# A change to a kernel

A Trainium2 kernel in Tile. Each change is traced through the code before it is run; then its result is given, and at the end why.

## The inputs

From the reference program:

~~~python
D_MODEL = 2048
BATCH = 1
SEQ = 512
DEPTH = 1
CHUNK = 64
Q_BLOCK = 128
SB_HEADS = 8
SB_HEAD_DIM = 128
SB_WIDTH = SB_HEADS * SB_HEAD_DIM
SGU_GROUPS = 8
SGU_GROUP_DIM = 128
SGU_WIDTH = SGU_GROUPS * SGU_GROUP_DIM
SGU_LEN = 128
D_FF = 4 * D_MODEL
IN_COLS = 3 * SB_WIDTH + 2 * SGU_WIDTH + 2 * D_MODEL
EPS = 1e-6
kernel_name = "hybrid_stickbreak_sgu_block"
_drawn_inputs = setup_inputs
def setup_inputs(seed: int = 0) -> dict:
    key = jax.random.key(seed)
    ks = jax.random.split(key, 16)
    f32 = jnp.float32
    nrm = lambda k, shape, s: jax.random.normal(k, shape, f32) * s
    return {
        "x": nrm(ks[0], (BATCH, SEQ, D_MODEL), 1.0),
        "g_mix": 1.0 + nrm(ks[1], (DEPTH, D_MODEL), 0.05),
        "w_in": nrm(ks[2], (DEPTH, D_MODEL, IN_COLS), D_MODEL ** -0.5),
        "g_q": 1.0 + nrm(ks[3], (DEPTH, SB_HEADS, SB_HEAD_DIM), 0.05),
        "g_k": 1.0 + nrm(ks[4], (DEPTH, SB_HEADS, SB_HEAD_DIM), 0.05),
        "sgu_ln_g": 1.0 + nrm(ks[5], (DEPTH, SGU_WIDTH), 0.05),
        "sgu_ln_b": nrm(ks[6], (DEPTH, SGU_WIDTH), 0.02),
        "w_spatial": nrm(ks[7], (DEPTH, SGU_GROUPS, SGU_LEN, SGU_LEN), SGU_LEN ** -0.5),
        "b_spatial": 1.0 + nrm(ks[8], (DEPTH, SGU_GROUPS, SGU_LEN), 0.05),
        "w_oa": nrm(ks[9], (DEPTH, SB_WIDTH, D_MODEL), SB_WIDTH ** -0.5),
        "w_ob": nrm(ks[10], (DEPTH, SGU_WIDTH, D_MODEL), SGU_WIDTH ** -0.5),
        "w_out": nrm(ks[11], (DEPTH, D_MODEL, D_MODEL), D_MODEL ** -0.5),
        "g_ff": 1.0 + nrm(ks[12], (DEPTH, D_MODEL), 0.05),
        "w_ff1": nrm(ks[13], (DEPTH, D_MODEL, D_FF), D_MODEL ** -0.5),
        "w_ff2": nrm(ks[14], (DEPTH, D_FF, D_MODEL), D_FF ** -0.5),
    }
def setup_inputs(seed=0):
    import zlib
    import numpy as np
    out = dict(_drawn_inputs(seed))
    spreads = {}
    factors = {'g_q': 7.947, 'g_k': 7.617, 'sgu_ln_g': 3.799, 'sgu_ln_b': 8.0, 'b_spatial': 3.626}
    for name, (base, spread) in spreads.items():
        noise = np.random.default_rng([zlib.crc32(name.encode()), seed]).standard_normal(out[name].shape)
        drawn = base * np.exp(spread * noise) if base else spread * noise
        out[name] = __import__('jax').numpy.asarray(drawn.astype(out[name].dtype))
    for name, factor in factors.items():
        out[name] = (out[name] * factor).astype(out[name].dtype)
    return out
~~~

## The kernel

This version passes the check below.

~~~python
from contextlib import ExitStack
import concourse.bass as bass
import concourse.tile as tile
from concourse import mybir
from concourse.masks import make_identity
from concourse._compat import with_exitstack
F32 = mybir.dt.float32
F32R = mybir.dt.float32r
AF = mybir.ActivationFunctionType
ALU = mybir.AluOpType
AX = mybir.AxisListType
P = 128
D = 2048
S = 512
NTB = S // P
KT = D // P
HEADS = 8
SBW = 1024
SGW = 1024
GROUPS = 8
DFF = 4 * D
EPS = 1e-6
CK = 2
W = 512
@with_exitstack
def tile_hybrid_layer(ctx: ExitStack, tc: tile.TileContext, x, g_mix, w_in, g_q, g_k, ln_g, ln_b,
                      w_sp, b_sp, w_oa, w_ob, w_out, g_ff, w_ff1, w_ff2, out):
    nc = tc.nc
    const = ctx.enter_context(tc.tile_pool(name="const", bufs=1))
    wpool = ctx.enter_context(tc.tile_pool(name="wpool", bufs=3))
    small = ctx.enter_context(tc.tile_pool(name="small", bufs=8))
    slots = ctx.enter_context(tc.tile_pool(name="slots", bufs=80))
    ps_acc = ctx.enter_context(tc.tile_pool(name="ps_acc", bufs=6, space=bass.MemoryType.PSUM))
    ps_aux = ctx.enter_context(tc.tile_pool(name="ps_aux", bufs=2, space=bass.MemoryType.PSUM))
    def slot(name, dt=F32):
        return slots.tile([P, 512], dt, name=name, tag="slot")
    def acc(name):
        return ps_acc.tile([P, 512], F32, name=name, tag="acc")
    def aux(name):
        return ps_aux.tile([P, 512], F32, name=name, tag="aux")
    def tiny(n, name):
        return small.tile([P, n], F32, name=name, tag=f"tiny{n}")
    def f32(ap):
        return ap.bitcast(F32)
    def mm3(o, lh, rh, start, stop):
        nc.tensor.matmul(o, lhsT=lh[0], rhs=rh[0], start=start, stop=False)
        nc.tensor.matmul(o, lhsT=lh[0], rhs=rh[1], start=False, stop=False)
        nc.tensor.matmul(o, lhsT=lh[1], rhs=rh[0], start=False, stop=stop)
    state = {"load": None}
    def weight(wap, kt, c0):
        raw = wpool.tile([P, CK, W], F32, name="w_raw", tag="w_raw")
        state["load"] = nc.sync.dma_start(
            out=raw, in_=wap[kt * P:(kt + CK) * P, c0:c0 + W].rearrange("(k p) c -> p k c", p=P))
        hi = wpool.tile([P, CK, W], F32R, name="w_hi", tag="w_hi")
        nc.scalar.copy(out=hi, in_=raw)
        lo = wpool.tile([P, CK, W], F32R, name="w_lo", tag="w_lo")
        nc.vector.tensor_tensor(out=lo, in0=raw, in1=f32(hi), op=ALU.subtract)
        return hi, lo
    def split(src, name, scale=None):
        hi, lo = slot(name + "_hi", F32R), slot(name + "_lo", F32R)
        split_to(hi, lo, src, scale)
        return hi, lo
    def split_to(hi, lo, src, scale=None):
        if scale is None:
            nc.scalar.copy(out=hi, in_=src)
            nc.vector.tensor_tensor(out=lo, in0=src, in1=f32(hi), op=ALU.subtract)
        else:
            nc.scalar.activation(out=hi, in_=src, func=AF.Copy, scale=scale)
            nc.vector.scalar_tensor_tensor(out=lo, in0=src, scalar=scale, in1=f32(hi),
                                           op0=ALU.mult, op1=ALU.subtract)
    def by_token(wap, c0, lhs, nk, evac, name):
        o = [acc(name) for _ in range(NTB)]
        for kt in range(0, nk, CK):
            hi, lo = weight(wap, kt, c0)
            for tb in range(NTB):
                for k in range(CK):
                    a = [part[:, tb * P:(tb + 1) * P] for part in lhs(kt + k)]
                    mm3(o[tb], a, (hi[:, k, :], lo[:, k, :]), kt + k == 0, kt + k == nk - 1)
        for tb in range(NTB):
            evac(tb, o[tb])
    def by_column(wap, c0, rhs, nk, evac, name):
        o = [acc(name) for _ in range(W // P)]
        for kt in range(0, nk, CK):
            hi, lo = weight(wap, kt, c0)
            for c in range(W // P):
                for k in range(CK):
                    a = [part[:, k, c * P:(c + 1) * P] for part in (hi, lo)]
                    mm3(o[c], a, rhs(kt + k), kt + k == 0, kt + k == nk - 1)
        for c in range(W // P):
            evac(c, o[c])
    ident = const.tile([P, P], F32, name="ident")
    make_identity(nc, ident)
    ones = const.tile([P, P], F32, name="ones")
    nc.gpsimd.memset(ones, 1.0)
    past = const.tile([P, P], F32, name="past")
    nc.gpsimd.memset(past, 1.0)
    nc.gpsimd.affine_select(out=past, in_=past, compare_op=ALU.is_gt, fill=0.0, base=0,
                            pattern=[[-1, P]], channel_multiplier=1)
    later = const.tile([P, S], F32, name="later")
    nc.gpsimd.memset(later, 0.0)
    nc.gpsimd.affine_select(out=later[:, S - P:], in_=later[:, S - P:], compare_op=ALU.is_gt,
                            fill=1.0, base=0, pattern=[[-1, P]], channel_multiplier=1)
    mhalf = const.tile([P, 4], F32, name="mhalf")
    nc.gpsimd.memset(mhalf, -0.5)
    def rsqrt(ms, n, name):
        r = tiny(n, name)
        nc.gpsimd.tensor_tensor(out=r, in0=ms, in1=mhalf[:, :n], op=ALU.pow)
        return r
    xq = {}
    def load_x(q):
        for tb in range(NTB):
            t = slot("xq")
            nc.sync.dma_start(out=t, in_=x[tb * P:(tb + 1) * P, q * 512:(q + 1) * 512])
            xq[tb, q] = t
    load_x(0)
    gains = const.tile([48, P], F32, name="gains")
    nc.sync.dma_start(out=gains[0:16, :], in_=g_mix.rearrange("o (k p) -> (o k) p", p=P))
    nc.sync.dma_start(out=gains[16:32, :], in_=g_ff.rearrange("o (k p) -> (o k) p", p=P))
    nc.sync.dma_start(out=gains[32:40, :], in_=g_q[0])
    nc.sync.dma_start(out=gains[40:48, :], in_=g_k[0])
    gp = aux("gp")
    nc.tensor.transpose(out=gp[:, :48], in_=gains, identity=ident[:48, :48])
    gT = const.tile([P, 48], F32, name="gT")
    nc.vector.tensor_copy(out=gT, in_=gp[:, :48])
    for q in range(1, 4):
        load_x(q)
    hT = []
    for kt in range(KT):
        t = aux("xT")
        for tb in range(NTB):
            c = (kt % 4) * P
            nc.tensor.transpose(out=t[:, tb * P:(tb + 1) * P], in_=xq[tb, kt // 4][:, c:c + P],
                                identity=ident)
        hT.append(split(t, "hT", gT[:, kt:kt + 1]))
    hT_of = lambda k: hT[k]
    ss = const.tile([P, NTB, 4], F32, name="ss")
    for q in range(4):
        for tb in range(NTB):
            sq = slot("sq")
            nc.scalar.activation(out=sq, in_=xq[tb, q], func=AF.Square,
                                 accum_out=ss[:, tb, q:q + 1])
    ms = tiny(4, "ms")
    nc.vector.tensor_reduce(out=ms, in_=ss, axis=AX.X, op=ALU.add)
    nc.vector.tensor_scalar(out=ms, in0=ms, scalar1=1.0 / D, scalar2=EPS, op0=ALU.mult, op1=ALU.add)
    rstd = const.tile([P, NTB], F32, name="rstd")
    nc.gpsimd.tensor_tensor(out=rstd, in0=ms, in1=mhalf, op=ALU.pow)
    rp = aux("rp")
    for tb in range(NTB):
        dg = slot("dg")
        nc.vector.tensor_scalar(out=dg[:, :P], in0=ident, scalar1=rstd[:, tb:tb + 1], scalar2=None,
                                op0=ALU.mult)
        nc.tensor.matmul(rp[:, tb * P:(tb + 1) * P], lhsT=ones, rhs=dg[:, :P], start=True, stop=True)
    rstd_b = const.tile([P, S], F32, name="rstd_b")
    nc.vector.tensor_copy(out=rstd_b, in_=rp)
    win = w_in[0]
    oT = []
    for half in range(2):
        def heads_of(c0, g0, name):
            n = []
            def evac(tb, o):
                raw = slot(name + "_raw")
                nc.scalar.activation(out=raw, in_=o, func=AF.Copy, scale=rstd[:, tb:tb + 1])
                sq = slot("sq")
                nc.gpsimd.tensor_tensor(out=sq, in0=raw, in1=raw, op=ALU.mult)
                m = tiny(4, "m")
                nc.vector.tensor_reduce(out=m, in_=sq.rearrange("p (h d) -> p h d", d=P), axis=AX.X,
                                        op=ALU.add)
                nc.vector.tensor_scalar(out=m, in0=m, scalar1=1.0 / P, scalar2=EPS, op0=ALU.mult,
                                        op1=ALU.add)
                r = rsqrt(m, 4, "r")
                nq = slot(name + "_n")
                nc.vector.tensor_tensor(out=nq.rearrange("p (h d) -> p h d", d=P),
                                        in0=raw.rearrange("p (h d) -> p h d", d=P),
                                        in1=r.unsqueeze(2).to_broadcast([P, 4, P]), op=ALU.mult)
                n.append(nq)
            by_token(win, c0 + half * W, hT_of, KT, evac, name)
            parts = []
            for h in range(4):
                t = aux(name + "T")
                for tb in range(NTB):
                    nc.tensor.transpose(out=t[:, tb * P:(tb + 1) * P], in_=n[tb][:, h * P:(h + 1) * P],
                                        identity=ident)
                g = g0 + half * 4 + h
                parts.append(split(t, name + "T", gT[:, g:g + 1]))
            return parts
        qT = heads_of(0, 32, "q")
        kT = heads_of(SBW, 40, "k")
        v = []
        by_token(win, 2 * SBW + half * W, hT_of, KT,
                 lambda tb, o, v=v: v.append(split(o, "v", rstd[:, tb:tb + 1])), "v")
        scale = float(P) ** -0.5
        for h in range(4):
            a = []
            for tb in range(NTB):
                n = (tb + 1) * P
                z = aux("z")
                mm3(z[:, :n], [q[:, tb * P:n] for q in qT[h]], [k[:, :n] for k in kT[h]], True, True)
                beta, keep = slot("beta"), slot("keep")
                nc.scalar.activation(out=beta[:, :n], in_=z[:, :n], func=AF.Sigmoid, scale=scale)
                nc.scalar.activation(out=keep[:, :n], in_=z[:, :n], func=AF.Sigmoid, scale=-scale)
                rest = small.tile([P, S + 1], F32, name="rest", tag="rest", bufs=2)
                nc.gpsimd.memset(rest[:, n:n + 1], 1.0)
                nc.vector.tensor_tensor_scan(out=rest[:, :n][:, ::-1], data0=keep[:, :n][:, ::-1],
                                             data1=later[:, S - n:][:, ::-1], initial=1.0,
                                             op0=ALU.mult, op1=ALU.max)
                nc.gpsimd.tensor_tensor(out=beta[:, n - P:n], in0=beta[:, n - P:n], in1=past,
                                        op=ALU.mult)
                at = slot("a")
                nc.vector.tensor_tensor(out=at[:, :n], in0=beta[:, :n], in1=rest[:, 1:n + 1],
                                        op=ALU.mult)
                a.append(at)
            aT = []
            for sb in range(NTB):
                t = aux("aT")
                for tb in range(sb, NTB):
                    nc.tensor.transpose(out=t[:, tb * P:(tb + 1) * P], in_=a[tb][:, sb * P:(sb + 1) * P],
                                        identity=ident)
                hi, lo = slot("aT_hi", F32R), slot("aT_lo", F32R)
                split_to(hi[:, sb * P:], lo[:, sb * P:], t[:, sb * P:])
                aT.append((hi, lo))
            o = aux("o")
            for sb in range(NTB):
                mm3(o[:, sb * P:], [p[:, h * P:(h + 1) * P] for p in v[sb]],
                    [p[:, sb * P:] for p in aT[sb]], sb == 0, sb == NTB - 1)
            oT.append(split(o, "oT"))
    def gate(c0, name):
        g = []
        def evac(c, o):
            s = slot(name)
            nc.vector.tensor_tensor(out=s, in0=o, in1=rstd_b, op=ALU.mult)
            nc.scalar.activation(out=s, in_=s, func=AF.Sigmoid)
            g.append(s)
        by_column(win, c0, hT_of, KT, evac, name)
        return g
    GA = 3 * SBW + 2 * SGW
    merged_a = []
    for j in range(D // W):
        g = gate(GA + j * W, "ga")
        def evac_a(c, o):
            m = slot("merged_a")
            nc.vector.tensor_tensor(out=m, in0=o, in1=g[c], op=ALU.mult)
            merged_a.append(m)
        by_column(w_oa[0], j * W, lambda k: oT[k], SBW // P, evac_a, "ya")
    vg = {}
    VS = 3 * SBW + SGW
    for half in range(2):
        def evac_v(tb, o):
            t = slot("vg")
            nc.scalar.activation(out=t, in_=o, func=AF.Gelu, scale=rstd[:, tb:tb + 1])
            vg[tb, half] = t
        by_token(win, VS + half * W, hT_of, KT, evac_v, "vg")
    ref = state["load"]
    lng, lnb = [], []
    with tc.issue_after(ref.ins):
        for half in range(2):
            for src, dst, nm in ((ln_g, lng, "lng"), (ln_b, lnb, "lnb")):
                t = slot(nm)
                nc.sync.dma_start(out=t, in_=src[:, half * W:(half + 1) * W].to_broadcast([P, W]))
                dst.append(t)
    vn = {}
    for tb in range(NTB):
        st = tiny(12, "st")
        for half in range(2):
            nc.vector.bn_stats(out=st[:, half * 6:half * 6 + 6], in_=vg[tb, half])
        mv = tiny(2, "mv")
        nc.vector.bn_aggr(out=mv, in_=st)
        ve = tiny(1, "ve")
        nc.vector.tensor_scalar(out=ve, in0=mv[:, 1:2], scalar1=EPS, scalar2=None, op0=ALU.add)
        r = rsqrt(ve, 1, "r")
        for half in range(2):
            t = vg[tb, half]
            y = slot("y")
            nc.vector.tensor_scalar(out=y, in0=t, scalar1=mv[:, 0:1], scalar2=r, op0=ALU.subtract,
                                    op1=ALU.mult)
            nc.gpsimd.tensor_tensor(out=y, in0=y, in1=lng[half], op=ALU.mult)
            nc.gpsimd.tensor_tensor(out=y, in0=y, in1=lnb[half], op=ALU.add)
            vn[tb, half] = split(y, "vn")
    u = []
    for half in range(2):
        def evac_u(c, o):
            t = slot("u")
            nc.vector.tensor_tensor(out=t, in0=o, in1=rstd_b, op=ALU.mult)
            nc.scalar.activation(out=t, in_=t, func=AF.Gelu)
            u.append(t)
        by_column(win, 3 * SBW + half * W, hT_of, KT, evac_u, "u")
    wsT = []
    with tc.issue_after(ref.ins):
        ws, bs = [], []
        for half in range(2):
            t = slot("ws")
            nc.sync.dma_start(out=t.rearrange("p (g j) -> p g j", g=4),
                              in_=w_sp[0, half * 4:half * 4 + 4].rearrange("g i j -> i g j"))
            ws.append(t)
            t = slot("bs")
            nc.sync.dma_start(out=t, in_=b_sp.rearrange("o g i -> o (g i)")[:, half * W:(half + 1) * W]
                              .to_broadcast([P, W]))
            bs.append(t)
    for half in range(2):
        t = aux("wsT")
        for g in range(4):
            nc.tensor.transpose(out=t[:, g * P:(g + 1) * P], in_=ws[half][:, g * P:(g + 1) * P],
                                identity=ident)
        m = slot("wsm")
        nc.vector.tensor_copy(out=m[:64, :], in_=t[:64, :])
        m3 = m.rearrange("p (g i) -> p g i", g=4)
        nc.vector.memset(m3[64:, :, :64], 0.0)
        nc.vector.tensor_copy(out=m3[64:, :, 64:], in_=t.rearrange("p (g i) -> p g i", g=4)[64:, :, 64:])
        wsT.append(split(m, "wsT"))
    sT = []
    for g in range(GROUPS):
        half, c = g // 4, (g % 4) * P
        o = aux("mix")
        for tb in range(NTB):
            mm3(o[:, tb * P:(tb + 1) * P], [p[:, c:c + P] for p in vn[tb, half]],
                [p[:, c:c + P] for p in wsT[half]], True, True)
        t = slot("smix")
        nc.vector.tensor_tensor(out=t.rearrange("p (b i) -> p b i", b=NTB),
                                in0=o.rearrange("p (b i) -> p b i", b=NTB),
                                in1=bs[half][:, c:c + P].unsqueeze(1).to_broadcast([P, NTB, P]),
                                op=ALU.add)
        nc.gpsimd.tensor_tensor(out=t, in0=t, in1=u[g], op=ALU.mult)
        sT.append(split(t, "sT"))
    mT = []
    for j in range(D // W):
        g = gate(GA + D + j * W, "gb")
        def evac_b(c, o):
            m = slot("merged")
            nc.vector.tensor_tensor(out=m, in0=o, in1=g[c], op=ALU.mult)
            nc.gpsimd.tensor_tensor(out=m, in0=m, in1=merged_a[j * 4 + c], op=ALU.add)
            mT.append(split(m, "mT"))
        by_column(w_ob[0], j * W, lambda k: sT[k], SGW // P, evac_b, "yb")
    x2 = {}
    h2T = []
    ss2 = const.tile([P, NTB, 4], F32, name="ss2")
    for j in range(D // W):
        def evac_x(tb, o):
            t = x2[tb, j]
            nc.vector.tensor_tensor(out=t, in0=o, in1=t, op=ALU.add)
            sq = slot("sq")
            nc.scalar.activation(out=sq, in_=t, func=AF.Square, accum_out=ss2[:, tb, j:j + 1])
        ref = state["load"]
        with tc.issue_after(ref.ins):
            for tb in range(NTB):
                t = slot("x2")
                nc.sync.dma_start(out=t, in_=x[tb * P:(tb + 1) * P, j * W:(j + 1) * W])
                x2[tb, j] = t
        by_token(w_out[0], j * W, lambda k: mT[k], KT, evac_x, "xo")
        for c in range(4):
            t = aux("x2T")
            for tb in range(NTB):
                nc.tensor.transpose(out=t[:, tb * P:(tb + 1) * P], in_=x2[tb, j][:, c * P:(c + 1) * P],
                                    identity=ident)
            k = 16 + j * 4 + c
            h2T.append(split(t, "h2T", gT[:, k:k + 1]))
    ms2 = tiny(4, "ms2")
    nc.vector.tensor_reduce(out=ms2, in_=ss2, axis=AX.X, op=ALU.add)
    nc.vector.tensor_scalar(out=ms2, in0=ms2, scalar1=1.0 / D, scalar2=EPS, op0=ALU.mult, op1=ALU.add)
    rr = const.tile([P, NTB], F32, name="rr")
    nc.vector.reciprocal(out=rr, in_=ms2)
    NF = 2
    for f in range(DFF // (NF * W)):
        act = []
        def evac_f(c, o):
            t = slot("relu")
            nc.scalar.activation(out=t, in_=o, func=AF.Relu)
            nc.vector.tensor_tensor(out=t, in0=t, in1=t, op=ALU.mult)
            act.append(split(t, "act"))
        for i in range(NF):
            by_column(w_ff1[0], (f * NF + i) * W, lambda k: h2T[k], KT, evac_f, "f1")
        for j in range(D // W):
            def evac_y(tb, o):
                t = x2[tb, j]
                nc.vector.scalar_tensor_tensor(out=t, in0=o, scalar=rr[:, tb:tb + 1], in1=t,
                                               op0=ALU.mult, op1=ALU.add)
                if f == DFF // (NF * W) - 1:
                    nc.sync.dma_start(out=out[tb * P:(tb + 1) * P, j * W:(j + 1) * W], in_=t)
            by_token(w_ff2[0][f * NF * W:(f + 1) * NF * W, :], j * W, lambda k: act[k], NF * W // P,
                     evac_y, "f2")
_INS = ["x", "g_mix", "w_in", "g_q", "g_k", "sgu_ln_g", "sgu_ln_b", "w_spatial", "b_spatial",
        "w_oa", "w_ob", "w_out", "g_ff", "w_ff1", "w_ff2"]
def kernel(**inputs):
    import numpy as np
    import concourse.bacc as bacc
    from concourse.bass_utils import run_bass_kernel_spmd as run
    nc = bacc.Bacc("TRN2", target_bir_lowering=False, num_devices=1)
    arrays, args = {}, {}
    for name in _INS:
        a = np.ascontiguousarray(inputs[name])
        arrays[f"in_{name}_dram"] = a
        args[name] = nc.dram_tensor(f"in_{name}_dram", a.shape, mybir.dt.from_np(a.dtype),
                                    kind="ExternalInput").ap()
    out = nc.dram_tensor("out_0_dram", (S, D), F32, kind="ExternalOutput").ap()
    args["x"] = args["x"][0]
    with tile.TileContext(nc) as tc:
        tile_hybrid_layer(tc, *[args[n] for n in _INS], out)
    r = run(nc, [arrays], core_ids=[0])
    return r.results[0]["out_0_dram"].reshape(1, S, D)
~~~

## The check

Each version is built for the chip and then run in the instruction-level simulator with its race detector on. The run must end, and the outputs must be finite and agree with the reference within bounds. A version can fail by a data race, a semaphore race, a deadlock, NaN or inf, wrong values, a read of memory that it has not written, or a refusal by the build. The simulator fills memory that was never written with NaN and refuses most reads of bytes that still belong to an earlier tile. Tile gives a tile its slot at its first write; tiles of one tag take their slots in the order in which the code first writes them, while other ready work may be reordered; a deadlock over slots is found when the kernel is built.

## Change 1, to the kernel above

~~~diff
--- before.py
+++ after.py
@@ -1,3 +1,4 @@
+import collections
 from contextlib import ExitStack
 import concourse.bass as bass
 import concourse.tile as tile
@@ -30,8 +31,8 @@
     wpool = ctx.enter_context(tc.tile_pool(name="wpool", bufs=3))
     small = ctx.enter_context(tc.tile_pool(name="small", bufs=8))
     slots = ctx.enter_context(tc.tile_pool(name="slots", bufs=80))
-    ps_acc = ctx.enter_context(tc.tile_pool(name="ps_acc", bufs=6, space=bass.MemoryType.PSUM))
-    ps_aux = ctx.enter_context(tc.tile_pool(name="ps_aux", bufs=2, space=bass.MemoryType.PSUM))
+    ps_acc = ctx.enter_context(tc.tile_pool(name="ps_acc", bufs=5, space=bass.MemoryType.PSUM))
+    ps_aux = ctx.enter_context(tc.tile_pool(name="ps_aux", bufs=3, space=bass.MemoryType.PSUM))
     def slot(name, dt=F32):
         return slots.tile([P, 512], dt, name=name, tag="slot")
     def acc(name):
@@ -47,13 +48,20 @@
         nc.tensor.matmul(o, lhsT=lh[0], rhs=rh[1], start=False, stop=False)
         nc.tensor.matmul(o, lhsT=lh[1], rhs=rh[0], start=False, stop=stop)
     state = {"load": None}
+    behind = collections.deque()
+    def step():
+        if behind:
+            behind.popleft()()
+    def flush():
+        while behind:
+            step()
     def weight(wap, kt, c0):
-        raw = wpool.tile([P, CK, W], F32, name="w_raw", tag="w_raw")
+        raw = wpool.tile([P, CK, W], F32, name="w_raw", tag="w_raw", bufs=3)
         state["load"] = nc.sync.dma_start(
             out=raw, in_=wap[kt * P:(kt + CK) * P, c0:c0 + W].rearrange("(k p) c -> p k c", p=P))
-        hi = wpool.tile([P, CK, W], F32R, name="w_hi", tag="w_hi")
+        hi = wpool.tile([P, CK, W], F32R, name="w_hi", tag="w_hi", bufs=3)
         nc.scalar.copy(out=hi, in_=raw)
-        lo = wpool.tile([P, CK, W], F32R, name="w_lo", tag="w_lo")
+        lo = wpool.tile([P, CK, W], F32R, name="w_lo", tag="w_lo", bufs=3)
         nc.vector.tensor_tensor(out=lo, in0=raw, in1=f32(hi), op=ALU.subtract)
         return hi, lo
     def split(src, name, scale=None):
@@ -76,6 +84,7 @@
                 for k in range(CK):
                     a = [part[:, tb * P:(tb + 1) * P] for part in lhs(kt + k)]
                     mm3(o[tb], a, (hi[:, k, :], lo[:, k, :]), kt + k == 0, kt + k == nk - 1)
+            step()
         for tb in range(NTB):
             evac(tb, o[tb])
     def by_column(wap, c0, rhs, nk, evac, name):
@@ -86,6 +95,7 @@
                 for k in range(CK):
                     a = [part[:, k, c * P:(c + 1) * P] for part in (hi, lo)]
                     mm3(o[c], a, rhs(kt + k), kt + k == 0, kt + k == nk - 1)
+            step()
         for c in range(W // P):
             evac(c, o[c])
     ident = const.tile([P, P], F32, name="ident")
@@ -96,9 +106,9 @@
     nc.gpsimd.memset(past, 1.0)
     nc.gpsimd.affine_select(out=past, in_=past, compare_op=ALU.is_gt, fill=0.0, base=0,
                             pattern=[[-1, P]], channel_multiplier=1)
-    later = const.tile([P, S], F32, name="later")
+    later = const.tile([P, P], F32, name="later")
     nc.gpsimd.memset(later, 0.0)
-    nc.gpsimd.affine_select(out=later[:, S - P:], in_=later[:, S - P:], compare_op=ALU.is_gt,
+    nc.gpsimd.affine_select(out=later, in_=later, compare_op=ALU.is_gt,
                             fill=1.0, base=0, pattern=[[-1, P]], channel_multiplier=1)
     mhalf = const.tile([P, 4], F32, name="mhalf")
     nc.gpsimd.memset(mhalf, -0.5)
@@ -122,107 +132,126 @@
     nc.tensor.transpose(out=gp[:, :48], in_=gains, identity=ident[:48, :48])
     gT = const.tile([P, 48], F32, name="gT")
     nc.vector.tensor_copy(out=gT, in_=gp[:, :48])
-    for q in range(1, 4):
-        load_x(q)
     hT = []
-    for kt in range(KT):
-        t = aux("xT")
+    def load_h(q):
+        for kt in range(4 * q, 4 * q + 4):
+            t = aux("xT")
+            for tb in range(NTB):
+                c = (kt % 4) * P
+                nc.tensor.transpose(out=t[:, tb * P:(tb + 1) * P], in_=xq[tb, q][:, c:c + P],
+                                    identity=ident)
+            hT.append(split(t, "hT", gT[:, kt:kt + 1]))
+    def hT_of(k):
+        if k == len(hT):
+            load_h(k // 4)
+        return hT[k]
+    ss = const.tile([P, NTB, 4], F32, name="ss")
+    rstd = const.tile([P, NTB], F32, name="rstd")
+    rstd_b = const.tile([P, S], F32, name="rstd_b")
+    def scale_of_x():
+        for q in range(4):
+            for tb in range(NTB):
+                sq = slot("sq")
+                nc.scalar.activation(out=sq, in_=xq[tb, q], func=AF.Square,
+                                     accum_out=ss[:, tb, q:q + 1])
+        ms = tiny(4, "ms")
+        nc.vector.tensor_reduce(out=ms, in_=ss, axis=AX.X, op=ALU.add)
+        nc.vector.tensor_scalar(out=ms, in0=ms, scalar1=1.0 / D, scalar2=EPS, op0=ALU.mult, op1=ALU.add)
+        nc.gpsimd.tensor_tensor(out=rstd, in0=ms, in1=mhalf, op=ALU.pow)
+        rp = aux("rp")
         for tb in range(NTB):
-            c = (kt % 4) * P
-            nc.tensor.transpose(out=t[:, tb * P:(tb + 1) * P], in_=xq[tb, kt // 4][:, c:c + P],
-                                identity=ident)
-        hT.append(split(t, "hT", gT[:, kt:kt + 1]))
-    hT_of = lambda k: hT[k]
-    ss = const.tile([P, NTB, 4], F32, name="ss")
-    for q in range(4):
-        for tb in range(NTB):
+            dg = slot("dg")
+            nc.vector.tensor_scalar(out=dg[:, :P], in0=ident, scalar1=rstd[:, tb:tb + 1], scalar2=None,
+                                    op0=ALU.mult)
+            nc.tensor.matmul(rp[:, tb * P:(tb + 1) * P], lhsT=ones, rhs=dg[:, :P], start=True, stop=True)
+        nc.vector.tensor_copy(out=rstd_b, in_=rp)
+    behind.extend([lambda: load_x(1), lambda: None, lambda: load_x(2), lambda: None,
+                   lambda: load_x(3), lambda: None, scale_of_x])
+    win = w_in[0]
+    oT = [None] * HEADS
+    scale = float(P) ** -0.5
+    def heads_of(c0, g0, half, name):
+        n, parts = [], []
+        def evac(tb, o):
+            raw = slot(name + "_raw")
+            nc.scalar.activation(out=raw, in_=o, func=AF.Copy, scale=rstd[:, tb:tb + 1])
             sq = slot("sq")
-            nc.scalar.activation(out=sq, in_=xq[tb, q], func=AF.Square,
-                                 accum_out=ss[:, tb, q:q + 1])
-    ms = tiny(4, "ms")
-    nc.vector.tensor_reduce(out=ms, in_=ss, axis=AX.X, op=ALU.add)
-    nc.vector.tensor_scalar(out=ms, in0=ms, scalar1=1.0 / D, scalar2=EPS, op0=ALU.mult, op1=ALU.add)
-    rstd = const.tile([P, NTB], F32, name="rstd")
-    nc.gpsimd.tensor_tensor(out=rstd, in0=ms, in1=mhalf, op=ALU.pow)
-    rp = aux("rp")
-    for tb in range(NTB):
-        dg = slot("dg")
-        nc.vector.tensor_scalar(out=dg[:, :P], in0=ident, scalar1=rstd[:, tb:tb + 1], scalar2=None,
-                                op0=ALU.mult)
-        nc.tensor.matmul(rp[:, tb * P:(tb + 1) * P], lhsT=ones, rhs=dg[:, :P], start=True, stop=True)
-    rstd_b = const.tile([P, S], F32, name="rstd_b")
-    nc.vector.tensor_copy(out=rstd_b, in_=rp)
-    win = w_in[0]
-    oT = []
+            nc.gpsimd.tensor_tensor(out=sq, in0=raw, in1=raw, op=ALU.mult)
+            m = tiny(4, "m")
+            nc.vector.tensor_reduce(out=m, in_=sq.rearrange("p (h d) -> p h d", d=P), axis=AX.X,
+                                    op=ALU.add)
+            nc.vector.tensor_scalar(out=m, in0=m, scalar1=1.0 / P, scalar2=EPS, op0=ALU.mult,
+                                    op1=ALU.add)
+            r = rsqrt(m, 4, "r")
+            raw3 = raw.rearrange("p (h d) -> p h d", d=P)
+            nc.vector.tensor_tensor(out=raw3, in0=raw3, in1=r.unsqueeze(2).to_broadcast([P, 4, P]),
+                                    op=ALU.mult)
+            n.append(raw)
+        by_token(win, c0 + half * W, hT_of, KT, evac, name)
+        def head(h):
+            t = aux(name + "T")
+            for tb in range(NTB):
+                nc.tensor.transpose(out=t[:, tb * P:(tb + 1) * P], in_=n[tb][:, h * P:(h + 1) * P],
+                                    identity=ident)
+            g = g0 + half * 4 + h
+            parts.append(split(t, name + "T", gT[:, g:g + 1]))
+        behind.extend([lambda h=h: head(h) for h in range(4)])
+        return parts
+    def attention(half, qT, kT, v):
+        a, aT = {}, {}
+        def weights(h):
+            room = {0: ("a", 384), 1: ("b", 0), 2: ("a", 0), 3: ("c", 0)}
+            beta = {k: slot("beta") for k in "abc"}
+            for tb in (3, 2, 1, 0):
+                n = (tb + 1) * P
+                key, c = room[tb]
+                z = aux("z")
+                mm3(z[:, :n], [q[:, tb * P:n] for q in qT[h]], [k[:, :n] for k in kT[h]], True, True)
+                b = beta[key][:, c:c + n]
+                keep = slot("keep")
+                nc.scalar.activation(out=keep[:, :n], in_=z[:, :n], func=AF.Sigmoid, scale=-scale)
+                nc.scalar.activation(out=b, in_=z[:, :n], func=AF.Sigmoid, scale=scale)
+                nc.vector.tensor_tensor(out=keep[:, n - P:n], in0=keep[:, n - P:n], in1=later, op=ALU.max)
+                rest = small.tile([P, S + 1], F32, name="rest", tag="rest", bufs=2)
+                nc.gpsimd.memset(rest[:, n:n + 1], 1.0)
+                nc.vector.tensor_tensor_scan(out=rest[:, :n][:, ::-1], data0=keep[:, :n][:, ::-1],
+                                             data1=keep[:, :n][:, ::-1], initial=1.0,
+                                             op0=ALU.mult, op1=ALU.min)
+                nc.gpsimd.tensor_tensor(out=b[:, n - P:], in0=b[:, n - P:], in1=past, op=ALU.mult)
+                nc.vector.tensor_tensor(out=b, in0=b, in1=rest[:, 1:n + 1], op=ALU.mult)
+                a[h, tb] = b
+        def turn(h):
+            hi = {k: slot("aT_hi", F32R) for k in "abc"}
+            lo = {k: slot("aT_lo", F32R) for k in "abc"}
+            for sb in range(NTB):
+                t = aux("aT")
+                for tb in range(sb, NTB):
+                    nc.tensor.transpose(out=t[:, tb * P:(tb + 1) * P],
+                                        in_=a[h, tb][:, sb * P:(sb + 1) * P], identity=ident)
+                key, c = {0: ("a", 0), 1: ("b", 0), 2: ("c", 0), 3: ("b", 384)}[sb]
+                n = S - sb * P
+                parts = hi[key][:, c:c + n], lo[key][:, c:c + n]
+                split_to(*parts, t[:, sb * P:])
+                aT[h, sb] = parts
+        def product(h):
+            o = aux("o")
+            for sb in range(NTB):
+                mm3(o[:, sb * P:], [p[:, h * P:(h + 1) * P] for p in v[sb]], aT[h, sb],
+                    sb == 0, sb == NTB - 1)
+            oT[half * 4 + h] = split(o, "oT")
+        steps = []
+        for h in range(4):
+            steps.append([lambda h=h: weights(h)])
+            steps.append(([lambda h=h: product(h - 1)] if h else []) + [lambda h=h: turn(h)])
+        steps.append([lambda: product(3)])
+        return [lambda fs=fs: [f() for f in fs] for fs in steps]
     for half in range(2):
-        def heads_of(c0, g0, name):
-            n = []
-            def evac(tb, o):
-                raw = slot(name + "_raw")
-                nc.scalar.activation(out=raw, in_=o, func=AF.Copy, scale=rstd[:, tb:tb + 1])
-                sq = slot("sq")
-                nc.gpsimd.tensor_tensor(out=sq, in0=raw, in1=raw, op=ALU.mult)
-                m = tiny(4, "m")
-                nc.vector.tensor_reduce(out=m, in_=sq.rearrange("p (h d) -> p h d", d=P), axis=AX.X,
-                                        op=ALU.add)
-                nc.vector.tensor_scalar(out=m, in0=m, scalar1=1.0 / P, scalar2=EPS, op0=ALU.mult,
-                                        op1=ALU.add)
-                r = rsqrt(m, 4, "r")
-                nq = slot(name + "_n")
-                nc.vector.tensor_tensor(out=nq.rearrange("p (h d) -> p h d", d=P),
-                                        in0=raw.rearrange("p (h d) -> p h d", d=P),
-                                        in1=r.unsqueeze(2).to_broadcast([P, 4, P]), op=ALU.mult)
-                n.append(nq)
-            by_token(win, c0 + half * W, hT_of, KT, evac, name)
-            parts = []
-            for h in range(4):
-                t = aux(name + "T")
-                for tb in range(NTB):
-                    nc.tensor.transpose(out=t[:, tb * P:(tb + 1) * P], in_=n[tb][:, h * P:(h + 1) * P],
-                                        identity=ident)
-                g = g0 + half * 4 + h
-                parts.append(split(t, name + "T", gT[:, g:g + 1]))
-            return parts
-        qT = heads_of(0, 32, "q")
-        kT = heads_of(SBW, 40, "k")
+        qT = heads_of(0, 32, half, "q")
+        kT = heads_of(SBW, 40, half, "k")
         v = []
         by_token(win, 2 * SBW + half * W, hT_of, KT,
                  lambda tb, o, v=v: v.append(split(o, "v", rstd[:, tb:tb + 1])), "v")
-        scale = float(P) ** -0.5
-        for h in range(4):
-            a = []
-            for tb in range(NTB):
-                n = (tb + 1) * P
-                z = aux("z")
-                mm3(z[:, :n], [q[:, tb * P:n] for q in qT[h]], [k[:, :n] for k in kT[h]], True, True)
-                beta, keep = slot("beta"), slot("keep")
-                nc.scalar.activation(out=beta[:, :n], in_=z[:, :n], func=AF.Sigmoid, scale=scale)
-                nc.scalar.activation(out=keep[:, :n], in_=z[:, :n], func=AF.Sigmoid, scale=-scale)
-                rest = small.tile([P, S + 1], F32, name="rest", tag="rest", bufs=2)
-                nc.gpsimd.memset(rest[:, n:n + 1], 1.0)
-                nc.vector.tensor_tensor_scan(out=rest[:, :n][:, ::-1], data0=keep[:, :n][:, ::-1],
-                                             data1=later[:, S - n:][:, ::-1], initial=1.0,
-                                             op0=ALU.mult, op1=ALU.max)
-                nc.gpsimd.tensor_tensor(out=beta[:, n - P:n], in0=beta[:, n - P:n], in1=past,
-                                        op=ALU.mult)
-                at = slot("a")
-                nc.vector.tensor_tensor(out=at[:, :n], in0=beta[:, :n], in1=rest[:, 1:n + 1],
-                                        op=ALU.mult)
-                a.append(at)
-            aT = []
-            for sb in range(NTB):
-                t = aux("aT")
-                for tb in range(sb, NTB):
-                    nc.tensor.transpose(out=t[:, tb * P:(tb + 1) * P], in_=a[tb][:, sb * P:(sb + 1) * P],
-                                        identity=ident)
-                hi, lo = slot("aT_hi", F32R), slot("aT_lo", F32R)
-                split_to(hi[:, sb * P:], lo[:, sb * P:], t[:, sb * P:])
-                aT.append((hi, lo))
-            o = aux("o")
-            for sb in range(NTB):
-                mm3(o[:, sb * P:], [p[:, h * P:(h + 1) * P] for p in v[sb]],
-                    [p[:, sb * P:] for p in aT[sb]], sb == 0, sb == NTB - 1)
-            oT.append(split(o, "oT"))
+        behind.extend(attention(half, qT, kT, v))
     def gate(c0, name):
         g = []
         def evac(c, o):
@@ -234,8 +263,10 @@
         return g
     GA = 3 * SBW + 2 * SGW
     merged_a = []
+    ga = [gate(GA, "ga"), gate(GA + W, "ga")]
+    flush()
     for j in range(D // W):
-        g = gate(GA + j * W, "ga")
+        g = ga[j] if j < 2 else gate(GA + j * W, "ga")
         def evac_a(c, o):
             m = slot("merged_a")
             nc.vector.tensor_tensor(out=m, in0=o, in1=g[c], op=ALU.mult)
@@ -258,7 +289,7 @@
                 nc.sync.dma_start(out=t, in_=src[:, half * W:(half + 1) * W].to_broadcast([P, W]))
                 dst.append(t)
     vn = {}
-    for tb in range(NTB):
+    def normed(tb):
         st = tiny(12, "st")
         for half in range(2):
             nc.vector.bn_stats(out=st[:, half * 6:half * 6 + 6], in_=vg[tb, half])
@@ -275,6 +306,7 @@
             nc.gpsimd.tensor_tensor(out=y, in0=y, in1=lng[half], op=ALU.mult)
             nc.gpsimd.tensor_tensor(out=y, in0=y, in1=lnb[half], op=ALU.add)
             vn[tb, half] = split(y, "vn")
+    behind.extend([lambda tb=tb: normed(tb) for tb in range(NTB)])
     u = []
     for half in range(2):
         def evac_u(c, o):
@@ -295,7 +327,7 @@
             nc.sync.dma_start(out=t, in_=b_sp.rearrange("o g i -> o (g i)")[:, half * W:(half + 1) * W]
                               .to_broadcast([P, W]))
             bs.append(t)
-    for half in range(2):
+    def spatial(half):
         t = aux("wsT")
         for g in range(4):
             nc.tensor.transpose(out=t[:, g * P:(g + 1) * P], in_=ws[half][:, g * P:(g + 1) * P],
@@ -304,10 +336,11 @@
         nc.vector.tensor_copy(out=m[:64, :], in_=t[:64, :])
         m3 = m.rearrange("p (g i) -> p g i", g=4)
         nc.vector.memset(m3[64:, :, :64], 0.0)
-        nc.vector.tensor_copy(out=m3[64:, :, 64:], in_=t.rearrange("p (g i) -> p g i", g=4)[64:, :, 64:])
+        nc.vector.tensor_copy(out=m3[64:, :, 64:],
+                              in_=t.rearrange("p (g i) -> p g i", g=4)[64:, :, 64:])
         wsT.append(split(m, "wsT"))
     sT = []
-    for g in range(GROUPS):
+    def mixed(g):
         half, c = g // 4, (g % 4) * P
         o = aux("mix")
         for tb in range(NTB):
@@ -320,9 +353,14 @@
                                 op=ALU.add)
         nc.gpsimd.tensor_tensor(out=t, in0=t, in1=u[g], op=ALU.mult)
         sT.append(split(t, "sT"))
+    flush()
+    spatial(0)
+    spatial(1)
+    behind.extend([lambda g=g: mixed(g) for g in range(GROUPS)])
     mT = []
     for j in range(D // W):
         g = gate(GA + D + j * W, "gb")
+        flush()
         def evac_b(c, o):
             m = slot("merged")
             nc.vector.tensor_tensor(out=m, in0=o, in1=g[c], op=ALU.mult)
@@ -345,13 +383,14 @@
                 nc.sync.dma_start(out=t, in_=x[tb * P:(tb + 1) * P, j * W:(j + 1) * W])
                 x2[tb, j] = t
         by_token(w_out[0], j * W, lambda k: mT[k], KT, evac_x, "xo")
-        for c in range(4):
+        def turned(c, j=j):
             t = aux("x2T")
             for tb in range(NTB):
                 nc.tensor.transpose(out=t[:, tb * P:(tb + 1) * P], in_=x2[tb, j][:, c * P:(c + 1) * P],
                                     identity=ident)
             k = 16 + j * 4 + c
             h2T.append(split(t, "h2T", gT[:, k:k + 1]))
+        behind.extend([lambda c=c, turned=turned: turned(c) for c in range(4)])
     ms2 = tiny(4, "ms2")
     nc.vector.tensor_reduce(out=ms2, in_=ss2, axis=AX.X, op=ALU.add)
     nc.vector.tensor_scalar(out=ms2, in0=ms2, scalar1=1.0 / D, scalar2=EPS, op0=ALU.mult, op1=ALU.add)
@@ -391,7 +430,7 @@
                                     kind="ExternalInput").ap()
     out = nc.dram_tensor("out_0_dram", (S, D), F32, kind="ExternalOutput").ap()
     args["x"] = args["x"][0]
-    with tile.TileContext(nc) as tc:
+    with tile.TileContext(nc, schedule_with_timeline_sim=True) as tc:
         tile_hybrid_layer(tc, *[args[n] for n in _INS], out)
     r = run(nc, [arrays], core_ids=[0])
     return r.results[0]["out_0_dram"].reshape(1, S, D)
~~~

### Trace

1. The diff, hunk by hunk.
 - `import collections`.
 - PSUM pools go from 6+2 to 5+3 banks.
 - `behind`, `step`, `flush` are new; the three weight tags get an explicit `bufs=3`.
 - `step()` follows each K pair in `by_token` and `by_column`.
 - `later` shrinks from [P,512] to [P,P].
 - `load_x(1..3)`, the `hT` transposes and the `rstd`/`rstd_b` work become lazy or deferred.
 - `heads_of` normalises `raw` in place and defers the turns of its heads.
 - Attention is cut into 9 deferred steps, packs `beta` and `aT` in shared slots, and uses a new scan form.
 - Two `ga` gates are hoisted, followed by `flush()`.
 - `normed`, `spatial`, `mixed` and `turned` become functions, most of them deferred.
 - `schedule_with_timeline_sim=True` is set.

2. PSUM and SBUF space. Each tile is [P,512] F32, 2048 bytes, one bank; 5+3=8 banks, all that exist. `bufs=3` equals the `wpool` default. `later` gives back 1536 bytes. Nothing grows.

3. First `by_token` (q, half 0), by hand. It has 16/2=8 trips. Trip 0 calls `hT_of(0)` with `len(hT)`=0, so `load_h(0)` makes entries 0..3 from `xq[tb,0]`, loaded by `load_x(0)`. The steps after trips 0, 2 and 4 load x quarters 1, 2 and 3. Index 4 is asked for in trip 2, 8 in trip 4, 12 in trip 6, each after its load. The step after trip 6 is `scale_of_x`, with all 16 `xq` present. `evac` reads `rstd` after trip 7, and `rstd_b` is first read by a gate much later. The writers precede in code order, so Tile records the dependencies.

4. Can transposes and attention products in the middle of an accumulation clear its bits? The Trainium skill says a first matmul clears its own 2 KiB bank on the quadrants it writes. `acc` and `aux` tiles occupy whole, separate banks, so the open `acc` groups are untouched. Inside `o` of `product`, sb=0 starts over all 512 columns, and later sb add to subranges, as before.

5. Are heads ready when attention reads them? Half 0: k's 8 steps pop the 4 q heads; v's pop the 4 k heads; then 9 attention steps are queued. Half 1: q's 8 steps pop all but `product(3)`; k's pop that and 4 q heads; v's pop 4 k heads. `ga[0]` pops 8 more steps, `ga[1]` the ninth, then `flush()`. So `oT` has no `None` left before `lambda k: oT[k]`. `half`, `qT`, `kT` and `v` are arguments and the `h=h` defaults bind, so nothing is captured late.

6. Packing. `room`: slot "a" holds tb=2 at 0..384 and tb=0 at 384..512; "b" holds tb=1 at 0..256; "c" holds tb=3 at 0..512. No overlap. In `turn`: a 0..512 (sb 0), b 0..384 (sb 1) and 384..512 (sb 3), c 0..256 (sb 2). Widths match `o[:, sb * P:]`. `a[h, tb][:, sb*P:...]` needs sb≤tb, which `range(sb, NTB)` gives, so no unwritten byte is read.

7. The scan. Before, the state was max(keep·state, later), forced to 1 where j≥p in the diagonal block. Now `keep` is raised to 1 there by `ALU.max` with `later` (fill 1 where p−j>0 fails). Running backwards from 1.0, the state stays 1 through those columns, then multiplies. The new `min` with `keep` changes nothing because state≤1 makes keep·state≤keep. `rest[:, n:n+1]` is memset, so `rest[:, 1:n+1]` is fully written. The values agree.

8. `raw` in place: GPSIMD's square and the reduction precede through tracked dependencies, and input and output patterns are identical. The transposes read `raw` after the multiply. The new max has two SBUF inputs, both starting at partition 0, which is legal.

9. Slots, limit 80. End of x: 32 `hT` + 16 `xq` + 1 `sq` = 49. Half 0 attention starts at 32+24=56 and peaks near 65. Half 1 starts at 32+8 `oT`+24=64; `turn(0)` reaches 60+3+6=69, and about 73 follows. `normed`: 32 hT+16 merged+4 gains/biases+16 vn+about 2 = 70. After `u`: 72, `ws`/`bs` 76, `spatial` peaks at 79, leaving 78.

10. Is `mixed` too large? After g=0: 79 (u is 7, sT is 2). At g=1, with `t` and both parts: 32+16+16+6+2+4+4+1=81. That is above 80, so code order alone does not suffice. The earlier code had this same count. There the mix matmuls run ahead: `vn` half 0 and `wsT[0]` are last read by mix g=3, which needs no slot, only an `aux` bank. Those reads release 8+2 slots.

11. Does that escape survive interleaving with the `gb` gate? With three `aux` banks, mix 3 reuses mix 0's bank, free once t0's add is done; t0 precedes the stall. Between lie `gb` weight loads, splits and matmuls, which use `wpool` and four already obtainable `acc` banks, no "slot" tile. The gate's evacuation slots come only after trip 7. So mix 2 and 3 can become ready while lo of g=1 waits; no cycle closes. This does require the scheduler to pass a waiting split, a freedom Tile grants to other ready work.

12. Merge phase: before gate 3's evacuation 76 are live, and its matmuls end `hT`. At x2 j=3: 32 mT+16 x2+24 h2T=72, plus `sq`. FFN: 16+32+16=64 plus temporaries.

13. No flush follows the last `turned`. Does `h2T` fall short? The first FFN `by_column` starts with 12 entries, and the steps after trips 0..3 append 12..15. Index 12 is first asked for in trip 6. `j=j` and `turned=turned` bind the right column. The residual update of `x2` by `evac_y` comes after these transposes.

14. `schedule_with_timeline_sim=True` is decided by builder code not printed here; the verdict does not rest on it.

15. Weighing. No race, unwritten read or value change was found. The riskiest spot is the 81st slot at `mixed(1)`; the last reads of `vn` in mix 3, which wait on no slot, close it. The forecast is a pass, with a slot deadlock as the leading alternative.

Verdict before the run: it passes the check (chance of passing: 80 in 100).

### Result

The version passed the check.

## Why change 1 passed

A near version deadlocked:

~~~text
DeadlockException: Deadlock detected!
Tile wsT_lo_5590 (needed by I-5592, InstTensorTensor from kernel.py::74) is waiting for a slot of tag 'slot' of pool 'slots' (bufs=76); all of that tag's slots are held by bs_5574, bs_5578, hT_hi_125, hT_hi_134, hT_hi_143, hT_hi_152, hT_hi_229, hT_hi_238, hT_hi_247, hT_hi_256, hT_hi_333, hT_hi_342, hT_hi_351, hT_hi_360, hT_hi_437, hT_hi_446, hT_hi_455, hT_hi_464, hT_lo_126, hT_lo_135, hT_lo_144, hT_lo_153, hT_lo_230, hT_lo_239, hT_lo_248, hT_lo_257, hT_lo_334, hT_lo_343, hT_lo_352, hT_lo_361, hT_lo_438, hT_lo_447, hT_lo_456, hT_lo_465, merged_a_3532, merged_a_3534, merged_a_3536, merged_a_3538 [cut]
[cut]
~~~

From that version to this one (the hunks that bear on the fault; 3 others are left out):

~~~diff
--- before.py
+++ after.py
@@ -31,7 +31,7 @@
     wpool = ctx.enter_context(tc.tile_pool(name="wpool", bufs=3))
     small = ctx.enter_context(tc.tile_pool(name="small", bufs=8))
-    slots = ctx.enter_context(tc.tile_pool(name="slots", bufs=76))
-    ps_acc = ctx.enter_context(tc.tile_pool(name="ps_acc", bufs=6, space=bass.MemoryType.PSUM))
-    ps_aux = ctx.enter_context(tc.tile_pool(name="ps_aux", bufs=2, space=bass.MemoryType.PSUM))
+    slots = ctx.enter_context(tc.tile_pool(name="slots", bufs=80))
+    ps_acc = ctx.enter_context(tc.tile_pool(name="ps_acc", bufs=5, space=bass.MemoryType.PSUM))
+    ps_aux = ctx.enter_context(tc.tile_pool(name="ps_aux", bufs=3, space=bass.MemoryType.PSUM))
     def slot(name, dt=F32):
         return slots.tile([P, 512], dt, name=name, tag="slot")
~~~

The tightest place before mixing is `spatial`. When it runs, the live tiles of tag "slot" are 32 `hT`, 16 `merged_a`, 16 `vn`, 8 `u` and 2 `bs`, 74 in all once the transposes have ended the 2 `ws`, which need only `aux` banks. For half 0, `m` and `wsT_hi` make 76, and `lo` needs one more while `m` is still being read.

The near version had `bufs=76`. Its message says `wsT_lo_5590` waits with every slot held, and the visible holders are `bs`, `hT` and `merged_a`. The list is cut, so the remaining holders are likely `vn`, `u`, `wsm` and `wsT_hi`; that count is exactly 76. Nothing can free one: `vn` and `bs[0]` are read by `mixed`, which needs the missing `wsT` part, and the matmuls that end `hT`, those of the fourth `gb` gate, take their `acc` banks behind the `w_ob` products, which need the `sT` that `mixed` makes.

`bufs=80` closes this: half 1 peaks at 74+2+3=79, and 78 remain. `mixed(1)` would then want an 81st slot for its last `lo`. The matmuls of mix 2 and mix 3 write only `aux` banks, so they can run ahead and end eight `vn` and two `wsT` slots.

The deciding rule, that a tile waits for a free slot of its tag and a cycle is found at build, comes from the checker's description and the message.

On a chip. No chip run of this version is shown, and a pass in the simulator leaves that open.

The trace in hindsight. The forecast was right. Steps 9 to 11 decided it: step 9 counted `spatial` at 79 against 80, the place where the near version with 76 stopped, and step 10 found the 81 of `mixed(1)` and its way out. Recounted: 32+16+16+8+2+4=78 after `spatial`, and 32+16+16+6+2+4+4+1=81. Step 9's "near 65" and "about 73" are estimates. Step 11 rested on the scheduler passing a waiting split, and step 14 left the `schedule_with_timeline_sim=True` argument open; the pass settles both for this build. The leading alternative named in step 15, a slot deadlock, is absent from the passing version.

To carry over. When work that shares one slot tag is deferred, count the live tiles at each split, including the source still being read, against `bufs`. Where the count exceeds it, find a last read that needs no new slot.
